# A change to a kernel

A Trainium2 kernel in Tile. Each change is traced through the code before it is run; then its result is given, and at the end why.

## The inputs

From the reference program:

~~~python
D_MODEL = 1024
BATCH = 1
SEQ = 2048
DEPTH = 1
HEAD_DIM = 64
D_MIX = D_MODEL
RG_WIDTH = 3 * D_MIX // 8
HG_WIDTH = 3 * D_MIX // 8
SC_WIDTH = D_MIX - RG_WIDTH - HG_WIDTH
RG_HEADS = RG_WIDTH // HEAD_DIM
HG_HEADS = HG_WIDTH // HEAD_DIM
RG_CONV = 4
SC_CONV = 3
FFN_CONV = 3
RG_C = 8.0
HG_CHUNK = 64
D_FF = 2816
PLE_DIM = 256
EPS = 1e-6
PROJ_SIZES = [RG_WIDTH, RG_WIDTH,
              HG_WIDTH, HG_WIDTH, HG_WIDTH, HG_WIDTH,
              SC_WIDTH, SC_WIDTH, SC_WIDTH]
N_PROJ = sum(PROJ_SIZES)
PROJ_SPLITS = [int(s) for s in np.cumsum(PROJ_SIZES)[:-1]]
kernel_name = 'hymba_style_rglru_hgrn2_shortconv_hybrid'
_drawn_inputs = setup_inputs
def setup_inputs(seed: int = 0) -> dict:
    key = jax.random.key(seed)
    ks = jax.random.split(key, 24)
    n = jax.random.normal
    f32 = jnp.float32
    u = jax.random.uniform(ks[10], (DEPTH, RG_WIDTH), f32, 0.9, 0.999)
    a0 = u ** (1.0 / RG_C)
    rg_lambda = jnp.log(a0) - jnp.log1p(-a0)
    return {
        'x': n(ks[0], (BATCH, SEQ, D_MODEL), f32),
        'p': n(ks[1], (DEPTH, BATCH, SEQ, PLE_DIM), f32),
        'norm_mix_gain': 1.0 + 0.02 * n(ks[2], (DEPTH, D_MODEL), f32),
        'w_in': n(ks[3], (DEPTH, D_MODEL, N_PROJ), f32) * D_MODEL ** -0.5,
        'rg_conv_w': n(ks[4], (DEPTH, RG_CONV, RG_WIDTH), f32) * RG_CONV ** -0.5,
        'rg_conv_b': 0.01 * n(ks[5], (DEPTH, RG_WIDTH), f32),
        'rg_w_r': n(ks[6], (DEPTH, RG_HEADS, HEAD_DIM, HEAD_DIM), f32) * HEAD_DIM ** -0.5,
        'rg_b_r': 0.01 * n(ks[7], (DEPTH, RG_HEADS, HEAD_DIM), f32),
        'rg_w_i': n(ks[8], (DEPTH, RG_HEADS, HEAD_DIM, HEAD_DIM), f32) * HEAD_DIM ** -0.5,
        'rg_b_i': 0.01 * n(ks[9], (DEPTH, RG_HEADS, HEAD_DIM), f32),
        'rg_lambda': rg_lambda,
        'hg_lower_bounds': 0.1 * n(ks[11], (DEPTH, HG_WIDTH), f32),
        'sc_conv_w': n(ks[12], (DEPTH, SC_CONV, SC_WIDTH), f32) * SC_CONV ** -0.5,
        'mix_out_gain': 1.0 + 0.02 * n(ks[13], (DEPTH, D_MIX), f32),
        'w_out': n(ks[14], (DEPTH, D_MIX, D_MODEL), f32) * D_MIX ** -0.5,
        'norm_ffn_gain': 1.0 + 0.02 * n(ks[15], (DEPTH, D_MODEL), f32),
        'ffn_w_up': n(ks[16], (DEPTH, D_MODEL, 2 * D_FF), f32) * D_MODEL ** -0.5,
        'ffn_conv_w': n(ks[17], (DEPTH, FFN_CONV, 2 * D_FF), f32) * FFN_CONV ** -0.5,
        'ffn_w_down': n(ks[18], (DEPTH, D_FF, D_MODEL), f32) * D_FF ** -0.5,
        'ple_w_proj': n(ks[19], (DEPTH, PLE_DIM, D_MODEL), f32) * PLE_DIM ** -0.5,
        'ple_w_gate': n(ks[20], (DEPTH, D_MODEL, D_MODEL), f32) * D_MODEL ** -0.5,
        'final_norm_gain': 1.0 + 0.02 * n(ks[21], (D_MODEL,), f32),
    }
def setup_inputs(seed=0):
    import zlib
    import numpy as np
    out = dict(_drawn_inputs(seed))
    spreads = {}
    factors = {'rg_b_r': 23.712,
     'rg_b_i': 8.0,
     'mix_out_gain': 4.031,
     'norm_ffn_gain': 5.063,
     'final_norm_gain': 7.536}
    for name, (base, spread) in spreads.items():
        noise = np.random.default_rng([zlib.crc32(name.encode()), seed]).standard_normal(out[name].shape)
        drawn = base * np.exp(spread * noise) if base else spread * noise
        out[name] = __import__('jax').numpy.asarray(drawn.astype(out[name].dtype))
    for name, factor in factors.items():
        out[name] = (out[name] * factor).astype(out[name].dtype)
    return out
~~~

## The kernel

This version passes the check below.

~~~python
from contextlib import ExitStack
import numpy as np
import concourse.bass as bass
import concourse.tile as tile
from concourse import mybir
from concourse._compat import with_exitstack
F32 = mybir.dt.float32
F32R = mybir.dt.float32r
I32 = mybir.dt.int32
AF = mybir.ActivationFunctionType
ALU = mybir.AluOpType
AX = mybir.AxisListType
P = 128
SEQ = 2048
NH = 2
TH = SEQ // NH
CH = 512
NC = TH // CH
D = 1024
KD = D // P
DFF = 2816
NJ = DFF // P
PLE = 256
NP = PLE // P
EPS = 1e-6
C = 64
NL = 6
KQ = KD // 2
VCOLS = [("g1", 8), ("g2", 8), ("g3", 8), ("gm", 8), ("rcw", 12), ("rcb", 3), ("rbr", 3), ("rbi", 3),
         ("lam", 3), ("hlb", 3), ("scw", 6), ("fcw", 132)]
VOFF = {}
NV = 0
for _n, _w in VCOLS:
    VOFF[_n] = NV
    NV += _w
KIDENT, KONES, KBLK = 0, 128, 129
NK = 257
@with_exitstack
def trunk(ctx, tc, xT, pT, w_in, w_out, w_up, w_down, w_pp, w_pg, wr_bd, wi_bd, vecs, consts, masks, out):
    nc = tc.nc
    cp = ctx.enter_context(tc.tile_pool(name="cp", bufs=1))
    wp = ctx.enter_context(tc.tile_pool(name="wp", bufs=3))
    bp = ctx.enter_context(tc.tile_pool(name="bp", bufs=40))
    dp = ctx.enter_context(tc.tile_pool(name="dp", bufs=1, space=bass.MemoryType.DRAM))
    sp = ctx.enter_context(tc.tile_pool(name="sp", bufs=4))
    mm = ctx.enter_context(tc.tile_pool(name="mm", bufs=2, space=bass.MemoryType.PSUM))
    sm = ctx.enter_context(tc.tile_pool(name="sm", bufs=4, space=bass.MemoryType.PSUM))
    ACT = nc.scalar.activation
    TT = nc.vector.tensor_tensor
    TS = nc.vector.tensor_scalar
    STT = nc.vector.scalar_tensor_tensor
    MUL, ADD, SUB = ALU.mult, ALU.add, ALU.subtract
    MM = nc.tensor.matmul
    uid = [0]
    last_split = [None, None]
    def nm(s):
        uid[0] += 1
        return f"{s}_{uid[0]}"
    def t4(name="t4", dt=F32):
        return bp.tile([P, TH], dt, tag="b", name=nm(name))
    def split_chunk(src, name, eng=None):
        t = t4(name, F32R)
        split(t[:, :CH], t[:, CH:], src, eng)
        return t
    def t2(name="t2"):
        return sp.tile([P, CH], F32, tag="t2", name=nm(name))
    def ps2(name="ps2"):
        return mm.tile([P, TH], F32, tag="mm", name=nm(name))
    def ps1(n=CH, name="ps1"):
        return sm.tile([P, n], F32, tag="sm", name=nm(name))
    def cks(c):
        return slice(c * CH, (c + 1) * CH)
    pools = {}
    def ftile(name, dt=F32):
        return pools["ff"].tile([P, TH], dt, tag="ff", name=nm(name))
    GROUPS = [[j, j + 1] for j in range(0, NJ, 2)]
    FIRST = 2
    def ple_chunks(last):
        return [(0, CH), (CH, CH // 2), (CH + CH // 2, CH // 2)] if last else [(0, CH), (CH, CH)]
    def kc(w):
        return w.rearrange("p k c -> p (k c)")
    def raw_w(src):
        raw = wp.tile([P, D], F32, tag="wr", name=nm("wr"))
        dst = raw if len(src.shape) == 2 else raw.rearrange("p (a b) -> p a b", b=src.shape[2])
        nc.sync.dma_start(dst, src)
        return raw
    def whole(src, tile_of):
        raw = raw_w(src)
        hi, lo = tile_of("wh", F32R), tile_of("wl", F32R)
        split(hi, lo, raw)
        return hi, lo
    raws = {}
    QS = [slice(0, CH), slice(CH, D)]
    def raw_pair(ab):
        raw = wp.tile([P, D], F32, tag="wr", name=nm("wr"))
        for sl, src in zip(QS, ab):
            nc.sync.dma_start(raw[:, sl], src)
        return raw
    def quarter(j, i, k):
        return kc(w_up[i * NJ + j])[:, QS[k]]
    def raw_q(src):
        raw = pools["ff"].tile([P, CH], F32, tag="q", name=nm("q"), bufs=3)
        dst = raw if len(src.shape) == 2 else raw.rearrange("p (a b) -> p a b", b=src.shape[2])
        nc.sync.dma_start(dst, src)
        return raw
    def one(src):
        t = t4("wt", F32R)
        split(t[:, :CH], t[:, CH:], src)
        return t
    def sums(*key):
        raws[key] = pools["ff"].tile([P, D], F32, tag="s", name=nm("s"), bufs=1)
        return raws[key]
    def up_jobs(hf, j):
        a, b, s = (hf, j, 0), (hf, j, 1), (hf, j, 2)
        def load0():
            raws[a] = raw_pair((quarter(j, 0, 0), quarter(j, 1, 0)))
        def load1():
            raws[b] = raw_pair((quarter(j, 1, 1), quarter(j, 0, 1)))
        def s1():
            t = sums(*s)
            TT(t[:, QS[0]], raws[a][:, QS[1]], raws[b][:, QS[0]], op=ADD)
            TT(t[:, QS[1]], t[:, QS[0]], raws[a][:, QS[0]], op=SUB)
            return one(t[:, QS[0]])
        def s4():
            t = raws[s]
            TT(t[:, QS[0]], raws[b][:, QS[1]], t[:, QS[1]], op=SUB)
            return one(t[:, QS[0]])
        def s3():
            t = raws[s]
            TT(t[:, QS[1]], raws[a][:, QS[0]], raws[a][:, QS[1]], op=SUB)
            return one(t[:, QS[1]])
        if j < FIRST:
            return [(("f", hf, j, 0), load0, lambda: one(raws[a][:, QS[0]])),
                    (("f", hf, j, 1), None, lambda: one(raws[a][:, QS[1]])),
                    (("f", hf, j, 2), load1, lambda: one(raws[b][:, QS[1]])),
                    (("f", hf, j, 3), None, lambda: one(raws[b][:, QS[0]]))]
        return [((1, hf, j), load0, lambda: one(raws[a][:, QS[0]])),
                ((5, hf, j), load1, s1),
                ((6, hf, j), None, lambda: one(raws[s][:, QS[1]])),
                ((2, hf, j), None, lambda: one(raws[b][:, QS[1]])),
                ((3, hf, j), None, s4),
                ((7, hf, j), None, s3)]
    def last_job(hf, j):
        def load():
            raws[hf, j, 3] = raw_q(quarter(j, 1, 1))
        return (4, hf, j), load, lambda: one(raws[hf, j, 3])
    def down_jobs(hf, gi):
        js = GROUPS[gi]
        per = 4 // len(js)
        jobs = []
        for i in range(KD // per):
            def load(i=i):
                src = w_down[i * per : (i + 1) * per, :, js[0] : js[-1] + 1, :].rearrange("m p j c -> p m (j c)")
                raws[hf, gi, "d", i] = raw_q(src)
            jobs.append((("d", hf, gi, i), load, lambda i=i: one(raws[hf, gi, "d", i])))
        return jobs
    IN_UNITS = [9, 6, 12, 15, 10, 7, 13, 16, 11, 8, 14, 0, 3, 1, 4, 2, 5, 20, 22, 18, 21, 23, 19, 17]
    wlist = []
    for hf in range(NH):
        wlist += [(("in", hf, m), lambda m=m: whole(kc(w_in[m]), t4)) for m in IN_UNITS]
        wlist += [(("out", hf, c, m), lambda m=m: whole(kc(w_out[m]), t4)) for c in range(NC) for m in range(KD)]
        firsts = [up_jobs(hf, j) for j in range(FIRST)]
        wlist += [job for i in (0, 2) for jobs in firsts for job in jobs[i : i + 2]]
        for j in range(FIRST, NJ):
            jobs = up_jobs(hf, j)
            if j > FIRST:
                jobs.insert(2, last_job(hf, j - 1))
            wlist += jobs
            if j % 2 == 0 and j < NJ - 2:
                wlist += down_jobs(hf, j // 2 - 1)
        wlist.append(last_job(hf, NJ - 1))
        for gi in range(len(GROUPS) - 2, len(GROUPS)):
            wlist += down_jobs(hf, gi)
        wlist += [(("pg", hf, t, m), lambda m=m: whole(kc(w_pg[m]), t4)) for t in range(len(ple_chunks(hf == NH - 1))) for m in range(KD)]
    wlist = [job if len(job) == 3 else (job[0], None, job[1]) for job in wlist]
    wat = {job[0]: i for i, job in enumerate(wlist)}
    wmade = {}
    wpos = [0, 0]
    def w_upto(n):
        while wpos[1] < min(n, len(wlist)):
            key, _, make = wlist[wpos[1]]
            while wpos[0] <= wpos[1]:
                load = wlist[wpos[0]][1]
                wpos[0] += 1
                if load:
                    load()
            wpos[1] += 1
            wmade[key] = make()
    def w_get(*key, ahead=2, loads=0):
        n = wat[key] + 1 + ahead
        w_upto(n)
        while wpos[0] < min(n + loads, len(wlist)):
            load = wlist[wpos[0]][1]
            wpos[0] += 1
            if load:
                load()
        return wmade.pop(key)
    def w_mlp(*key):
        return w_get(*key, ahead=3, loads=3)
    def split(hi, lo, src, eng=None):
        i = ACT(hi, src, AF.Copy)
        last_split[:] = i, (eng or nc.vector).tensor_tensor(lo, src, hi.bitcast(F32), op=SUB)
    def wsl(w, k):
        return w[0][:, k * P : (k + 1) * P], w[1][:, k * P : (k + 1) * P]
    def mm3(ps, wk, rk, start, stop, **kw):
        MM(ps, wk[0], rk[0], start=start, stop=False, **kw)
        MM(ps, wk[0], rk[1], start=False, stop=False, **kw)
        MM(ps, wk[1], rk[0], start=False, stop=stop, **kw)
    def hsl(t):
        return t[:, :CH], t[:, CH:]
    def proj_gen(ps, w, hs, order=None, k0=0, k1=KD):
        order = order or list(range(KD))
        for i in range(k0, k1):
            k = order[i]
            mm3(ps, wsl(w, k), hsl(hs[k]), i == 0, i == len(order) - 1)
            yield
    def run(g):
        for _ in g:
            pass
    kt = cp.tile([P, KBLK], F32, name="kt")
    ident = kt[:, KIDENT : KIDENT + P]
    onecol = kt[:, KONES : KONES + 1]
    blk = cp.tile([P, P], F32R, name="blk")
    vt = cp.tile([P, NV], F32, name="vt")
    def vec(name, i):
        o = VOFF[name] + i
        return vt[:, o : o + 1]
    epsc = cp.tile([P, 1], F32, name="epsc")
    class Norm:
        def __init__(self):
            self.acc = None
        def add(self, src, eng=None, big=False):
            n = src.shape[-1]
            sq = (t4("sq") if big else t2("sq"))[:, :n]
            ACT(sq, src, AF.Square)
            if self.acc is not None:
                (eng or nc.vector).tensor_tensor(self.acc, self.acc, sq, op=ADD)
            else:
                self.acc = sq
        def rstd(self):
            n = self.acc.shape[-1] // P
            pm = ps1(n, "pm")
            for t in range(n):
                MM(pm[:, t : t + 1], self.acc[:, t * P : (t + 1) * P], onecol, start=True, stop=True)
            v = sp.tile([P, 16], F32, tag="tiny", name=nm("v"), bufs=4)
            m, r, s, u = (v[:, 4 * i : 4 * i + n] for i in range(4))
            TS(m, pm, 1.0 / D, EPS, op0=MUL, op1=ADD)
            ACT(s, m, AF.Sqrt)
            nc.vector.reciprocal(r, s)
            TT(u, r, r, op=MUL)
            TT(u, u, m, op=MUL)
            TS(u, u, -0.5, 1.5, op0=MUL, op1=ADD)
            TT(r, r, u, op=MUL)
            self.r = r
        def bcast(self):
            n = self.r.shape[-1]
            pr = ps1(n * P, name="pr")
            for t in range(n):
                MM(pr[:, t * P : (t + 1) * P], self.r[:, t : t + 1].to_broadcast([P, P]), ident, start=True, stop=True)
            return pr
    def head_norm(y, gain, scale=1.0):
        sq = [t2("sqh") for _ in range(NC)]
        parts = []
        for c in range(NC):
            ACT(sq[c], y[:, cks(c)], AF.Square, scale=scale)
            parts.append(split_chunk(sq[c], "sqp"))
        yield
        yield
        for c in range(NC):
            pm = head_sum(parts[c], "pmh")
            ACT(sq[c], pm, AF.Ln, bias=epsc)
        for c in range(NC):
            ACT(sq[c], sq[c], AF.Exp, scale=-0.5)
            STT(y[:, cks(c)], y[:, cks(c)], gain, sq[c], op0=MUL, op1=MUL)
    def head_sum(parts, name):
        ps = ps1(name=name)
        MM(ps, blk, parts[:, :CH], start=True, stop=False)
        MM(ps, blk, parts[:, CH:], start=False, stop=True)
        return ps
    ms = cp.tile([P, 64], F32, name="ms")
    nc.vector.memset(ms, 0.0)
    lam = vt[:, VOFF["lam"] : VOFF["lam"] + 3]
    c_neg, c_y, c_s, c_s2, c_p, nc8, pc8 = (ms[:, 3 * i : 3 * i + 3] for i in range(7))
    lbw, lbs, hlb, hom = (ms[:, 24 + 3 * i : 27 + 3 * i] for i in range(4))
    g8 = ms[:, 40:43]
    def derived():
        TS(c_neg, lam, -1.0, None, op0=MUL)
        TT(c_y, lam, c_neg, op=ALU.min)
        ACT(c_y, c_y, AF.Exp)
        hl = vt[:, VOFF["hlb"] : VOFF["hlb"] + 3]
        TT(lbw, hl, hl, op=SUB)
        ACT(lbw, lbw, AF.Exp)
        nc.vector.reciprocal(lbs, lbw)
        TT(lbw, lbw, lbs, op=MUL)
        TT(hlb, lbw, lbw, op=SUB)
        TS(hom, hlb, -1.0, 1.0, op0=MUL, op1=ADD)
        TS(c_s, c_y, 2.0, None, op0=ADD)
        nc.vector.reciprocal(c_s2, c_s)
        TT(c_s, c_y, c_s2, op=MUL)
        TT(c_s2, c_s, c_s, op=MUL)
        nc.vector.memset(c_p, 1.0 / 17)
        for i in (15, 13, 11, 9, 7, 5, 3, 1):
            TT(c_p, c_p, c_s2, op=MUL)
            TS(c_p, c_p, 1.0 / i, None, op0=ADD)
        TT(c_p, c_p, c_s, op=MUL)
        TS(c_neg, c_neg, 0.0, None, op0=ALU.max)
        STT(c_p, c_p, 2.0, c_neg, op0=MUL, op1=ADD)
        TS(pc8, c_p, 8.0, None, op0=MUL)
        TS(nc8, c_p, -8.0, None, op0=MUL)
        TS(g8, vt[:, VOFF["gm"] + 3 : VOFF["gm"] + 6], 0.125, None, op0=MUL)
    utail = cp.tile([P, 3, 3], F32, name="utail")
    ctail = cp.tile([P, 2, 2], F32, name="ctail")
    ftail = cp.tile([P, 2 * NJ, 2], F32, name="ftail")
    hcar = cp.tile([P, 3], F32, name="hcar")
    scar = cp.tile([P, 3, C], F32, name="scar")
    def conv(dst, src, taps, bias, tail, first, last):
        n = len(taps)
        if bias is None:
            ACT(dst, src, AF.Copy, scale=taps[0])
        else:
            ACT(dst, src, AF.Identity, scale=taps[0], bias=bias)
        for d in range(1, n):
            STT(dst[:, d:TH], src[:, 0 : TH - d], taps[d], dst[:, d:TH], op0=MUL, op1=ADD)
            if not first:
                STT(dst[:, 0:d], tail[:, n - 1 - d : n - 1], taps[d], dst[:, 0:d], op0=MUL, op1=ADD)
        if not last:
            nc.vector.tensor_copy(tail, src[:, TH - n + 1 : TH])
    def h_apply(dst, xs, gain, pr, pool=()):
        for k in range(KD):
            s = t2("hx")
            STT(s, xs[k], vec(gain, k), pr, op0=MUL, op1=MUL)
            dst[k] = split_chunk(s, "h", nc.gpsimd if k in pool else None)
            yield
    def h_raw(dst, xs, gain, ks):
        for k in ks:
            t = dst[k] = t4("h", F32R)
            ACT(t[:, :CH], xs[k], AF.Copy, scale=vec(gain, k))
            STT(t[:, CH:], xs[k], vec(gain, k), t[:, :CH].bitcast(F32), op0=MUL, op1=SUB)
    def stats_stream(hf, c):
        n = Norm()
        for k in range(KD):
            s = t2("xs")
            nc.gpsimd.dma_start(s, xT[k, :, hf * TH + c * CH : hf * TH + (c + 1) * CH])
            n.add(s)
        n.rstd()
        return n
    nc.vector.memset(epsc, EPS)
    warm = cp.tile([P, 1], F32, name="warm")
    ACT(warm, epsc, AF.Sqrt)
    h = [[None] * KD for _ in range(NC)]
    x0 = [[], []]
    def x_load(xs, hf, c, eng):
        t0 = hf * TH + c * CH
        for k in range(0, KD, 2):
            t = t4("xl")
            eng.dma_start(t.rearrange("p (k t) -> p k t", k=2), xT[k : k + 2, :, t0 : t0 + CH].rearrange("k p t -> p k t"))
            xs += [t[:, :CH], t[:, CH:]]
    nc.sync.dma_start(vt, vecs)
    w_upto(1)
    x_load(x0[0], 0, 0, nc.sync)
    w_upto(2)
    x_load(x0[1], 0, 1, nc.sync)
    nc.sync.dma_start(kt, consts[:, :KBLK])
    norms = [Norm(), Norm()]
    for c in range(NC):
        h_raw(h[c], x0[c], "g1", range(KD))
    nc.vector.memset(hcar, 0.0)
    nc.vector.memset(scar, 0.0)
    for hf in range(NH):
        first, last = hf == 0, hf == NH - 1
        T0 = hf * TH
        mx = tc.alloc_tile_pool(name=f"mx{hf}", bufs=1)
        accs, qzs = [], []
        for i in range(NC):
            t = mx.tile([P, 8, P], F32, name=nm("acc"))
            nc.gpsimd.memset(t, 0.0)
            accs.append(t)
        for i in range(2):
            t = mx.tile([P, 8, 2, C], F32, name=nm("qz"))
            nc.gpsimd.memset(t, 0.0)
            qzs.append(t)
        y = [None] * KD
        z = {}
        rgw = mx.tile([P, 2, 2, 3, P], F32R, name=nm("rgw"))
        mk = mx.tile([P, NL - 1, C], I32, name=nm("mk"))
        def mixer_consts():
            nc.scalar.dma_start(mk, masks)
            for i, src in enumerate((wr_bd, wi_bd)):
                t = t4("rgw")[:, : 3 * P].rearrange("p (a b) -> p a b", b=P)
                nc.scalar.dma_start(t, src)
                split(rgw[:, i, 0], rgw[:, i, 1], t)
        def hg_f(j, ps):
            f, K = t4("f"), t4("K")
            ACT(f, ps, AF.Sigmoid)
            TS(f, f, hom[:, j : j + 1], hlb[:, j : j + 1], op0=MUL, op1=ADD)
            TS(K, f, -1.0, 1.0, op0=MUL, op1=ADD)
            T = t4("T")
            tl = [f]
            o = 0
            for l in range(NL):
                n = TH >> (l + 1)
                src = tl[-1].rearrange("p (n two) -> p n two", two=2)
                dst = T[:, o : o + n]
                TT(dst, src[:, :, 0], src[:, :, 1], op=MUL)
                tl.append(dst)
                o += n
            z["K", j], z["T", j] = K, tl
        def hg_q(j, ps):
            Q, dv = t4("Q"), t4("dv")
            ACT(Q, ps, AF.Silu)
            K, f = z["K", j], z["T", j][0]
            TT(dv, Q, K, op=MUL)
            TT(Q, Q, f, op=MUL)
            parts = [split_chunk(dv[:, cks(c)], "dp") for c in range(NC)]
            Kv, Qv, Fv = (t.rearrange("p (n two) -> p n two", two=2) for t in (K, Q, f))
            e = t2("l0")
            TT(e, Qv[:, :, 1], Kv[:, :, 0], op=MUL)
            parts.append(split_chunk(e, "lp"))
            TT(Qv[:, :, 1], Qv[:, :, 1], Fv[:, :, 0], op=MUL)
            TT(Kv[:, :, 0], Kv[:, :, 0], Fv[:, :, 1], op=MUL)
            z["Q", j], z["dv", j], z["dp", j] = Q, dv, parts
        def hg_v(j, ps):
            v = t4("v")
            ACT(v, ps, AF.Copy)
            z["v", j] = v
        def hg_g(j, ps):
            sg = t4("sg")
            ACT(sg, ps, AF.Silu)
            z["sg", j] = sg
            if y[3 + j] is not None:
                TT(y[3 + j], y[3 + j], sg, op=MUL)
        def rg_u(j, ps):
            u = t4("u")
            conv(u, ps, [vec("rcw", j * 4 + 3 - d) for d in range(4)], vec("rcb", j), utail[:, j, :], first, last)
            z["u", j] = u
            z["up", j] = [split_chunk(u[:, cks(c)], "up") for c in range(NC)]
        def rg_g(j, ps):
            g = t4("ge")
            ACT(g, ps, AF.Gelu_apprx_tanh)
            z["ge", j] = g
        def sc_c(j, ps):
            cc = t4("cc")
            ACT(cc, ps, AF.Copy)
            z["cc", j] = cc
        def sc_v(j, ps):
            cc, yt = z["cc", j], t4("ysc")
            TT(cc, cc, ps, op=MUL)
            conv(yt, cc, [vec("scw", j * 3 + 2 - d) for d in range(3)], None, ctail[:, j, :], first, last)
            z["y", j] = yt
        def sc_b(j, ps):
            TT(z["y", j], z["y", j], ps, op=MUL)
        EVAC = [(9, hg_f), (6, hg_q), (12, hg_v), (15, hg_g), (0, rg_u), (3, rg_g), (20, sc_c), (22, sc_v), (18, sc_b)]
        def evac(m, ps):
            if first:
                t = t4("zr")
                TT(t, ps, rn[0], op=MUL)
                ps = t
            for b0, fn in EVAC:
                if b0 <= m < b0 + (3 if b0 < 18 else 2):
                    fn(m - b0, ps)
        done = [0]
        def gemm():
            ws, pss = [w_get("in", hf, m) for m in IN_UNITS[:2]], [ps2("pz"), ps2("pz")]
            for c in range(NC):
                for i in range(2):
                    yield from proj_gen(pss[i][:, cks(c)], ws[i], h[c])
                    if c == NC - 1:
                        evac(IN_UNITS[i], pss[i])
                        done[0] += 1
            for m in IN_UNITS[2:]:
                w, ps = w_get("in", hf, m), ps2("pz")
                for c in range(NC):
                    yield from proj_gen(ps[:, cks(c)], w, h[c])
                evac(m, ps)
                done[0] += 1
        G = gemm()
        def fill(n):
            for _ in range(n):
                if next(G, 1) == 1:
                    return
        def fill_to(units):
            while done[0] < units and next(G, 1) is None:
                pass
        def weave(chain, units, steps):
            quanta = (units - done[0]) * NC * KD
            i = 0
            for _ in chain:
                i += 1
                fill(max(0, round(quanta * i / steps) - round(quanta * (i - 1) / steps)))
            fill_to(units)
        def hg_chain(j):
            K, Q, dv, v, tl = (z[n, j] for n in ("K", "Q", "dv", "v", "T"))
            parts = z["dp", j]
            Vv, Dv = (t.rearrange("p (n two) -> p n two", two=2) for t in (v, dv))
            e = t2("l0")
            for c in range(NC):
                pd = head_sum(parts[c], "pd")
                STT(dv[:, cks(c)], v[:, cks(c)], 64.0, pd, op0=MUL, op1=MUL)
            pd = head_sum(parts[NC], "pd")
            STT(e, Vv[:, :, 0], 64.0, pd, op0=MUL, op1=MUL)
            TT(Dv[:, :, 1], Dv[:, :, 1], e, op=ADD)
            for l in range(1, NL):
                hb = 1 << l
                n = TH // (2 * hb)
                qz = qzs[l % 2]
                Kv = K.rearrange("p (n two h) -> p n two h", two=2, h=hb)
                Qv = Q.rearrange("p (n two h) -> p n two h", two=2, h=hb)
                Tv = tl[l].rearrange("p (n two) -> p n two", two=2)
                for hd in range(2):
                    rows = slice(hd * C, (hd + 1) * C)
                    ACT(qz[rows, :, hd, :].rearrange("p a (n h) -> p a n h", h=hb),
                        Q[rows, :].rearrange("p (a n two h) -> p a n two h", a=8, two=2, h=hb)[:, :, :, 1, :], AF.Copy)
                TT(Qv[:, :, 1, :], Qv[:, :, 1, :], Tv[:, :, 0:1].to_broadcast([P, n, hb]), op=MUL)
                yield
                pls = []
                for c in range(NC):
                    pl = ps1(name="pl")
                    for t in range(4):
                        tk = c * CH + t * P
                        MM(pl[:, t * P : (t + 1) * P], K[:, tk : tk + P], qz[:, c * 4 + t].rearrange("p a b -> p (a b)"),
                           start=True, stop=True)
                    pls.append(pl)
                TT(Kv[:, :, 0, :], Kv[:, :, 0, :], Tv[:, :, 1:2].to_broadcast([P, n, hb]), op=MUL)
                for c in range(NC):
                    av = accs[c].rearrange("p a (n two h) -> p a n two h", two=2, h=hb)[:, :, :, 1, :]
                    mv = mk[:, l - 1, :].rearrange("p (n h) -> p n h", h=hb)[:, None, :, :].to_broadcast([P, 8, C // hb, hb])
                    nc.vector.copy_predicated(av, mv, pls[c].rearrange("p (a n h) -> p a n h", a=8, h=hb))
            yield
            prevS = scar[:, j, :]
            for c in range(NC):
                vT, kT = t2("vT"), t2("kT")
                for src, dst in ((v, vT), (K, kT)):
                    pt = ps1(name="pt")
                    for t in range(4):
                        tk = c * CH + t * P
                        nc.tensor.transpose(pt[:, t * P : (t + 1) * P], src[:, tk : tk + P], ident)
                    ACT(dst, pt, AF.Copy)
                yield
                pu = [ps1(4 * C, "pu"), ps1(4 * C, "pu")]
                for n in range(8):
                    t, rows = n // 2, slice((n % 2) * C, (n % 2) * C + C)
                    for hd in range(2):
                        cols = slice(t * P + hd * C, t * P + (hd + 1) * C)
                        MM(pu[n % 2][hd * C : (hd + 1) * C, t * C : (t + 1) * C], kT[rows, cols], vT[rows, cols],
                           start=True, stop=True)
                S = mx.tile([P, 8, C], F32, tag="S", name=nm("S"), bufs=2)
                Sin = []
                for n in range(8):
                    Sin.append(prevS)
                    STT(S[:, n, :], prevS, tl[NL][:, c * 8 + n : c * 8 + n + 1],
                        pu[n % 2][:, (n // 2) * C : (n // 2 + 1) * C], op0=MUL, op1=ADD)
                    prevS = S[:, n, :]
                pi = ps1(name="pi")
                for t in range(4):
                    for hd in range(2):
                        MM(pi[hd * C : (hd + 1) * C, t * P : (t + 1) * P], vT[:, t * P + hd * C : t * P + (hd + 1) * C],
                           accs[c][:, t * 2 + hd, :], start=True, stop=True)
                TT(dv[:, cks(c)], dv[:, cks(c)], pi, op=ADD)
                yield
                po = ps1(name="po")
                for n in range(8):
                    for hd in range(2):
                        rows = slice(hd * C, (hd + 1) * C)
                        MM(po[rows, n * C : (n + 1) * C], Sin[n][rows, :],
                           Q[rows, c * CH + n * C : c * CH + (n + 1) * C], start=True, stop=True)
                TT(dv[:, cks(c)], dv[:, cks(c)], po, op=ADD)
            if not last:
                nc.vector.tensor_copy(scar[:, j, :], prevS)
            yield from head_norm(dv, g8[:, j : j + 1], 0.125)
            if ("sg", j) in z:
                TT(dv, dv, z["sg", j], op=MUL)
            y[3 + j] = dv
        def rg_chain(j):
            u = z["u", j]
            parts = z["up", j]
            gates = [t4("r"), t4("ig")]
            for c in range(NC):
                for gi, bname in ((0, "rbr"), (1, "rbi")):
                    pg = ps1(name="pg")
                    mm3(pg, (rgw[:, gi, 0, j], rgw[:, gi, 1, j]), hsl(parts[c]), True, True)
                    ACT(gates[gi][:, cks(c)], pg, AF.Sigmoid, bias=vec(bname, j))
            r, ig = gates
            a = t4("a")
            ACT(a, r, AF.Exp, scale=nc8[:, j : j + 1])
            ACT(r, r, AF.Tanh, scale=pc8[:, j : j + 1])
            TT(u, u, ig, op=MUL)
            yield
            ACT(ig, a, AF.Square)
            STT(r, ig, 1.0, r, op0=ADD, op1=MUL)
            ACT(r, r, AF.Sqrt)
            TT(u, u, r, op=MUL)
            nc.vector.tensor_tensor_scan(u, a, u, 0.0 if first else hcar[:, j : j + 1], op0=MUL, op1=ADD)
            if not last:
                nc.vector.tensor_copy(hcar[:, j : j + 1], u[:, TH - 1 : TH])
            TT(u, u, z["ge", j], op=MUL)
            yield
            yield from head_norm(u, vec("gm", j))
            y[j] = u
        def sc_chain(j):
            yield
            yield from head_norm(z["y", j], vec("gm", 6 + j))
            y[6 + j] = z["y", j]
        order = [3, 4, 0, 1, 2, 6, 7, 5]
        ys = [[None] * KD for _ in range(NC)]
        def ysplit(k):
            for c in range(NC):
                ys[c][k] = split_chunk(y[k][:, cks(c)], "ys")
        if first:
            rn = [t4("rn")]
            fill(KD)
            for c in range(NC):
                for k in range(KD):
                    norms[c].add(x0[c][k], None, True)
                norms[c].rstd()
                fill(6)
                ACT(rn[0][:, cks(c)], norms[c].bcast(), AF.Copy)
            with tc.issue_after(last_split[0].ins), tc.issue_after(last_split[1].ins):
                derived()
            t = t4("blk")[:, :P]
            nc.scalar.dma_start(t, consts[:, KBLK:])
            ACT(blk, t, AF.Copy)
        mixer_consts()
        fill_to(4)
        weave(hg_chain(0), 8, 13)
        weave(hg_chain(1), 11, 13)
        weave(hg_chain(2), 15, 13)
        weave(rg_chain(0), 17, 4)
        weave(rg_chain(1), 19, 4)
        weave(rg_chain(2), 21, 4)
        weave(sc_chain(0), 23, 3)
        for k in order[:6]:
            ysplit(k)
        weave(sc_chain(1), 24, 3)
        ysplit(7)
        mx.release()
        pools["ff"] = ff = tc.alloc_tile_pool(name=f"ff{hf}", bufs=6)
        x = [None] * KD
        xd = [dp.tile([P, TH], F32, name=nm("xd")) for _ in range(KD)]
        def out_evac(c, m, ps, n):
            xr = t2("xr")
            nc.gpsimd.dma_start(xr, xT[m, :, T0 + c * CH : T0 + (c + 1) * CH])
            if c == 0:
                x[m] = t4("x")
            TT(x[m][:, cks(c)], xr, ps, op=ADD)
            n.add(x[m][:, cks(c)])
            if c == NC - 1:
                nc.gpsimd.dma_start(xd[m], x[m])
        X = {i: [None] * KQ for i in range(1, 8)}
        h0, h1 = [], []
        def hx(dst, k, c, pr):
            STT(dst, x[k][:, cks(c)], vec("g2", k), pr, op0=MUL, op1=MUL)
        def h2_first(pr):
            for i in range(KQ):
                t = t4("h0")
                h0.extend([t[:, :CH], t[:, CH:]])
            for k in range(KD):
                hx(h0[k], k, 0, pr)
                X[1 if k < KQ else 2][k % KQ] = split_chunk(h0[k], "h")
                yield
        def h2_second(pr):
            for i in range(KQ):
                t = t4("h1")
                h1.extend([t[:, :CH], t[:, CH:]])
            for q in range(KQ):
                hx(h1[q], q, 1, pr)
                TT(h0[q], h1[q], h0[q], op=SUB)
                X[5][q] = split_chunk(h0[q], "h")
            yield
            for q in range(KQ):
                hx(h1[KQ + q], KQ + q, 1, pr)
                X[3][q] = split_chunk(h1[KQ + q], "h")
            yield
            for q in range(KQ):
                TT(h0[q], h1[KQ + q], h0[q], op=SUB)
                X[6][q] = split_chunk(h0[q], "h")
            yield
            for q in range(KQ):
                TT(h1[q], h1[KQ + q], h1[q], op=SUB)
                X[7][q] = split_chunk(h1[q], "h")
            yield
            for q in range(KQ):
                TT(h0[KQ + q], h0[KQ + q], h0[q], op=SUB)
                X[4][q] = split_chunk(h0[KQ + q], "h")
        norms = [Norm(), Norm()]
        happ = iter(())
        for c in range(NC):
            for m0 in range(0, KD, 2):
                ps = ps2("po2")
                pr2 = [ps[:, cks(0)], ps[:, cks(1)]]
                if c == 0 and m0 == 0:
                    ws = [w_get("out", hf, c, m) for m in range(2)]
                    for i in range(2):
                        run(proj_gen(pr2[i], ws[i], ys[c], order, 0, 6))
                    for i in range(2):
                        run(proj_gen(pr2[i], ws[i], ys[c], order, 6, 7))
                    ysplit(5)
                    for i in range(2):
                        run(proj_gen(pr2[i], ws[i], ys[c], order, 7, 8))
                        out_evac(c, m0 + i, pr2[i], norms[c])
                else:
                    for i in range(2):
                        g = proj_gen(pr2[i], w_get("out", hf, c, m0 + i), ys[c], order)
                        for q, _ in enumerate(g):
                            if q % 4 == 1:
                                next(happ, None)
                        out_evac(c, m0 + i, pr2[i], norms[c])
                        if c == 1 and m0 == 0:
                            if i == 0:
                                norms[0].rstd()
                            else:
                                happ = h2_first(norms[0].bcast())
        run(happ)
        acts = {}
        def prod(ps, w, xs_, start, stop):
            for q in range(KQ):
                mm3(ps, wsl(hsl(w), q), hsl(xs_[q]), start and q == 0, stop and q == KQ - 1, skip_group_check=True)
        C0, C1 = cks(0), cks(1)
        def conv_gu(m, zt):
            t = ftile("gu")
            conv(t, zt, [vec("fcw", m * 3 + 2 - d) for d in range(3)], None, ftail[:, m, :], first, last)
            return t
        zs, post = {}, {}
        def g_conv(j):
            zs[j, "g"] = conv_gu(j, zs[j, 0])
        def g_silu(j):
            g = zs[j, "g"]
            ACT(g, g, AF.Silu)
        def u_conv(j):
            zs[j, "u"] = conv_gu(NJ + j, zs[j, 1])
        def gu_mul(j):
            g = zs[j, "g"]
            TT(g, g, zs[j, "u"], op=MUL)
        def gu_split(j):
            hi, lo = t4("ahi", F32R), t4("alo", F32R)
            split(hi, lo, zs[j, "g"])
            acts[j] = (hi, lo)
        def up_first():
            pairs = range(FIRST)
            w = {}
            sums0 = [[ps1(name="pa"), ps1(name="pa")], None]
            for j in pairs:
                zs[j, 0], zs[j, 1] = ftile("zg"), ftile("zu")
            for j in pairs:
                if j:
                    t = ps2("pbc")
                    sums0[j] = [t[:, C0], t[:, C1]]
                for i in range(2):
                    w[j, i] = w_get("f", hf, j, i)
                    prod(sums0[j][i], w[j, i], X[1], True, False)
                    ACT(zs[j, i][:, C1], sums0[j][i], AF.Copy)
                    if j == 0 and i == 0:
                        norms[1].rstd()
                    if j == 0 and i == 1:
                        h2 = h2_second(norms[1].bcast())
                        next(h2)
            for j in pairs:
                for i in range(2):
                    w[j, 2 + i] = w_get("f", hf, j, 2 + i, ahead=min(2, 3 - 2 * j - i))
                    prod(sums0[j][i], w[j, 2 + i], X[2], False, True)
                    ACT(zs[j, i][:, C0], sums0[j][i], AF.Copy)
                next(h2)
            sums1 = []
            for j in pairs:
                t = ps2("pbc")
                sums1.append([t[:, C0], t[:, C1]])
                for i in range(2):
                    prod(sums1[j][i], w[j, i], X[5], True, False)
            next(h2)
            for j in pairs:
                for i in range(2):
                    prod(sums1[j][i], w[j, 2 + i], X[3], False, True)
                    TT(zs[j, i][:, C1], zs[j, i][:, C1], sums1[j][i], op=ADD)
                if j == 0:
                    g_conv(0)
                    u_conv(0)
                    g_silu(0)
                    gu_mul(0)
                    gu_split(0)
                    run(h2)
                else:
                    g_conv(1)
        banks = {}
        def last_prod(j):
            A, zu = banks.pop(j), zs[j, 1]
            prod(A, w_mlp(4, hf, j), X[4], False, True)
            ACT(zu[:, C0], A, AF.Copy)
        def up(j):
            A, B = ps1(name="pa"), ps1(name="pb")
            banks[j] = A
            zg, zu = zs[j, 0], zs[j, 1] = ftile("zg"), ftile("zu")
            prod(A, w_mlp(1, hf, j), X[1], True, False)
            ACT(zg[:, C0], A, AF.Copy)
            if j % 2 == 0 or j == NJ - 1:
                g_silu(j - 1)
            prod(B, w_mlp(5, hf, j), X[5], True, False)
            ACT(zu[:, C1], B, AF.Copy)
            if j > FIRST:
                last_prod(j - 1)
            u_conv(j - 1)
            prod(A, w_mlp(6, hf, j), X[6], False, False)
            ACT(zg[:, C1], A, AF.Copy)
            gu_mul(j - 1)
            Cc = ps1(name="pc")
            prod(Cc, w_mlp(2, hf, j), X[2], True, True)
            TT(zg[:, C0], zg[:, C0], Cc, op=ADD)
            gu_split(j - 1)
            prod(B, w_mlp(3, hf, j), X[3], False, True)
            TT(zg[:, C1], zg[:, C1], B, op=ADD)
            prod(A, w_mlp(7, hf, j), X[7], False, False)
            TT(zu[:, C1], zu[:, C1], A, op=ADD)
            g_conv(j)
        xs = [[None] * KD for _ in range(NC)]
        def xsplit(c, k):
            xs[c][k] = split_chunk(x[k][:, cks(c)], "xs")
        def down_pair(gi, todo):
            js = GROUPS[gi]
            for m in range(KD):
                if m % 2 == 0:
                    w = w_mlp("d", hf, gi, m // 2)
                ps = ps2("pdn")
                for c in range(NC):
                    for i, j in enumerate(js):
                        mm3(ps[:, cks(c)], wsl(hsl(w), m % 2 * 2 + i), [a[:, cks(c)] for a in acts[j]], i == 0, i == 1)
                st = t4("st")
                ACT(st, ps, AF.Copy)
                nc.gpsimd.dma_start(xd[m], st, accum_op=ADD)
                if m == 0:
                    todo()
        def down_last(gi, todo=None):
            js = GROUPS[gi]
            final = gi == len(GROUPS) - 1
            def tile(m, c, w):
                ps = ps1(name="pdn")
                for i, j in enumerate(js):
                    mm3(ps, wsl(hsl(w), m % 2 * 2 + i), [a[:, cks(c)] for a in acts[j]], i == 0, i == 1)
                TT(x[m][:, cks(c)], x[m][:, cks(c)], ps, op=ADD)
            if not final:
                for m in range(KD):
                    if m % 2 == 0:
                        w = w_mlp("d", hf, gi, m // 2)
                    for c in range(NC):
                        tile(m, c, w)
                    if todo:
                        next(todo, None)
                return
            w = [w_mlp("d", hf, gi, i) for i in range(KD // 2)]
            for c in range(NC):
                for m in range(KD):
                    tile(m, c, w[m // 2])
                    xsplit(c, m)
        def stats_steps():
            for c in range(NC):
                n = Norm()
                for k in range(KD):
                    s = t2("xs")
                    nc.sync.dma_start(s, xT[k, :, T0 + TH + c * CH : T0 + TH + (c + 1) * CH])
                    n.add(s)
                    yield
                n.rstd()
                nstats.append(n)
        up_first()
        nstats = []
        stats = iter(()) if last else stats_steps()
        for j in range(FIRST, NJ):
            up(j)
            next(stats, None)
            if j % 2 == 0 and j < NJ - 2:
                down_pair(j // 2 - 1, lambda: g_silu(j))
        run(stats)
        j = NJ - 1
        for m in range(KD):
            x[m] = t4("x")
            nc.gpsimd.dma_start(x[m], xd[m])
        def last_steps():
            g_silu(j)
            yield
            u_conv(j)
            yield
            yield
            gu_mul(j)
            yield
            gu_split(j)
        last_prod(j)
        down_last(len(GROUPS) - 2, last_steps())
        down_last(len(GROUPS) - 1)
        ff.release()
        pl = tc.alloc_tile_pool(name=f"pl{hf}", bufs=1)
        pws = []
        for i in range(2):
            raw = wp.tile([P, D], F32, tag="wr", name=nm("wr"))
            hi, lo = (pl.tile([P, D], F32R, name=nm("pw")) for _ in range(2))
            nc.sync.dma_start(raw.rearrange("p (m a) -> p m a", m=4), w_pp[4 * i : 4 * i + 4].rearrange("m p k c -> p m (k c)"))
            split(hi, lo, raw)
            pws.append((hi, lo))
        def finish(sl, n, big):
            pr = n.bcast()
            w = sl.stop - sl.start
            for m in range(KD):
                s = (t4("o") if big else pl.tile([P, CH], F32, tag="o", name=nm("o"), bufs=2))[:, :w]
                STT(s, x[m][:, sl], vec("g3", m), pr, op0=MUL, op1=MUL)
                nc.sync.dma_start(out[m, :, T0 + sl.start : T0 + sl.stop], s)
                yield
        hn = [[None] * KD for _ in range(NC)]
        todo = iter(())
        before = None
        chunks = ple_chunks(last)
        for ci, (t0, n) in enumerate(chunks):
            c, o = t0 // CH, t0 % CH
            sl = slice(t0, t0 + n)
            raw, phi, plo = t4("pr"), t4("ph", F32R), t4("pl", F32R)
            nc.sync.dma_start(raw[:, : NP * n].rearrange("p (k t) -> p k t", k=NP),
                              pT[:, :, T0 + t0 : T0 + t0 + n].rearrange("k p t -> p k t"))
            split(phi[:, : NP * n], plo[:, : NP * n], raw[:, : NP * n])
            if ci == 1 and not last:
                xn = [[], []]
                for i in range(NC):
                    x_load(xn[i], hf + 1, i, nc.gpsimd)
                h0 = h_apply(hn[0], xn[0], "g1", nstats[0].bcast(), (1, 3, 5, 7))
            norm = Norm()
            for m in range(KD):
                pp = ps1(n, name="pp")
                for k in range(NP):
                    wk = [a[:, ((m % 4) * NP + k) * P : ((m % 4) * NP + k + 1) * P] for a in pws[m // 4]]
                    mm3(pp, wk, (phi[:, k * n : (k + 1) * n], plo[:, k * n : (k + 1) * n]), k == 0, k == NP - 1)
                ps = ps2("pgt")[:, :n]
                w = w_get("pg", hf, ci, m)
                for k in range(KD):
                    t = xs[c][k]
                    mm3(ps, wsl(w, k), (t[:, o : o + n], t[:, CH + o : CH + o + n]), k == 0, k == KD - 1)
                    if k % 4 == 1:
                        next(todo, None)
                g = t2("g")[:, :n]
                ACT(g, ps, AF.Sigmoid)
                TT(g, g, pp, op=MUL)
                TT(x[m][:, sl], x[m][:, sl], g, op=ADD)
                norm.add(x[m][:, sl])
                if ci and m == (1 if n < CH else 0):
                    before[1].rstd()
                if ci and m == (3 if n < CH else 1):
                    run(todo)
                    todo = finish(*before, last and ci > 1)
                    if not last:
                        todo = zip(todo, h0)
            before = (sl, norm)
        run(todo)
        if not last:
            run(h_apply(hn[1], xn[1], "g1", nstats[1].bcast(), (1, 3, 5, 7)))
        before[1].rstd()
        run(finish(*before, last))
        pl.release()
        h = hn
def _tiles(w, nk):
    k, m = w.shape
    return np.ascontiguousarray(w.reshape(nk, P, m // P, P).transpose(2, 1, 0, 3))
def _cols(v):
    return v.reshape(-1, P).T
def _consts():
    k = np.zeros((P, NK), np.float32)
    k[:, KIDENT : KIDENT + P] = np.eye(P)
    k[:, KONES] = 1.0
    for i in range(2):
        k[i * 64 : i * 64 + 64, KBLK + i * 64 : KBLK + i * 64 + 64] = 1.0 / 64
    s = np.arange(P)[:, None]
    mk = np.zeros((P, NL - 1, C), np.int32)
    for l in range(1, NL):
        hb = 1 << l
        i = np.arange(C)[None, :]
        t = (i // hb) * 2 * hb + hb + i % hb
        mk[:, l - 1, :] = (s // (2 * hb) == t // (2 * hb)) & (s % (2 * hb) < hb)
    return k, mk
def kernel(**inputs):
    import concourse.bacc as _bacc
    from concourse.bass_utils import run_bass_kernel_spmd as _run
    a = {k: np.asarray(v) for k, v in inputs.items()}
    def blockdiag(w):
        o = np.zeros((P, 3, P), np.float32)
        for i in range(6):
            r = (i % 2) * 64
            o[r : r + 64, i // 2, r : r + 64] = w[0, i]
        return o
    def taps(w):
        n, c = w.shape
        return w.reshape(n, c // P, P).transpose(2, 1, 0).reshape(P, -1)
    parts = {
        "g1": _cols(a["norm_mix_gain"][0]), "g2": _cols(a["norm_ffn_gain"][0]), "g3": _cols(a["final_norm_gain"]),
        "gm": _cols(a["mix_out_gain"][0]), "rcw": taps(a["rg_conv_w"][0]), "rcb": _cols(a["rg_conv_b"][0]),
        "rbr": _cols(a["rg_b_r"][0].reshape(-1)), "rbi": _cols(a["rg_b_i"][0].reshape(-1)),
        "lam": _cols(a["rg_lambda"][0]), "hlb": _cols(a["hg_lower_bounds"][0]), "scw": taps(a["sc_conv_w"][0]),
        "fcw": taps(a["ffn_conv_w"][0]),
    }
    consts, masks = _consts()
    arrs = [
        ("xT", np.ascontiguousarray(a["x"][0].T).reshape(KD, P, SEQ)),
        ("pT", np.ascontiguousarray(a["p"][0, 0].T).reshape(NP, P, SEQ)),
        ("w_in", _tiles(a["w_in"][0], KD)),
        ("w_out", _tiles(a["w_out"][0], KD)),
        ("w_up", _tiles(a["ffn_w_up"][0], KD)),
        ("w_down", _tiles(a["ffn_w_down"][0], NJ)),
        ("w_pp", _tiles(a["ple_w_proj"][0], NP)),
        ("w_pg", _tiles(a["ple_w_gate"][0], KD)),
        ("wr_bd", blockdiag(a["rg_w_r"])),
        ("wi_bd", blockdiag(a["rg_w_i"])),
        ("vecs", np.ascontiguousarray(np.concatenate([parts[n] for n, _ in VCOLS], 1))),
        ("consts", consts),
        ("masks", masks),
    ]
    nc = _bacc.Bacc("TRN2", target_bir_lowering=False, num_devices=1, dynamic_dma_scratch_size=1024)
    arrays, args = {}, []
    for n, v in arrs:
        arrays["in_" + n] = v
        args.append(nc.dram_tensor("in_" + n, v.shape, mybir.dt.from_np(v.dtype), kind="ExternalInput").ap())
    args.append(nc.dram_tensor("out_y", (KD, P, SEQ), F32, kind="ExternalOutput").ap())
    with tile.TileContext(nc) as tc:
        trunk(tc, *args)
    r = _run(nc, [arrays], core_ids=[0])
    o = r.results[0]["out_y"]
    return np.ascontiguousarray(o.reshape(D, SEQ).T).reshape(1, SEQ, D)
~~~

## The check

Each version is built for the chip and then run in the instruction-level simulator with its race detector on. The run must end, and the outputs must be finite and agree with the reference within bounds. A version can fail by a data race, a semaphore race, a deadlock, NaN or inf, wrong values, a read of memory that it has not written, or a refusal by the build. The simulator fills memory that was never written with NaN and refuses most reads of bytes that still belong to an earlier tile. Tile gives a tile its slot at its first write; tiles of one tag take their slots in the order in which the code first writes them, while other ready work may be reordered; a deadlock over slots is found when the kernel is built.

## Change 1, to the kernel above

~~~diff
--- before.py
+++ after.py
@@ -362,8 +362,9 @@
     x_load(x0[1], 0, 1, nc.sync)
     nc.sync.dma_start(kt, consts[:, :KBLK])
     norms = [Norm(), Norm()]
-    for c in range(NC):
-        h_raw(h[c], x0[c], "g1", range(KD))
+    h_raw(h[0], x0[0], "g1", range(KD))
+    w_upto(3)
+    h_raw(h[1], x0[1], "g1", range(KD))
     nc.vector.memset(hcar, 0.0)
     nc.vector.memset(scar, 0.0)
     for hf in range(NH):
@@ -453,25 +454,31 @@
         def evac(m, ps):
             if first:
                 t = t4("zr")
-                TT(t, ps, rn[0], op=MUL)
+                for c in range(NC):
+                    TT(t[:, cks(c)], ps[c], rn[:, cks(c)], op=MUL)
                 ps = t
             for b0, fn in EVAC:
                 if b0 <= m < b0 + (3 if b0 < 18 else 2):
                     fn(m - b0, ps)
         done = [0]
         def gemm():
-            ws, pss = [w_get("in", hf, m) for m in IN_UNITS[:2]], [ps2("pz"), ps2("pz")]
-            for c in range(NC):
-                for i in range(2):
-                    yield from proj_gen(pss[i][:, cks(c)], ws[i], h[c])
-                    if c == NC - 1:
-                        evac(IN_UNITS[i], pss[i])
-                        done[0] += 1
-            for m in IN_UNITS[2:]:
+            n = 0
+            if first:
+                n = 3
+                ws = [w_get("in", hf, m, ahead=1) for m in IN_UNITS[:n]]
+                pss = [ps2("pz"), ps2("pz")]
+                pss = [[t[:, cks(c)] for c in range(NC)] for t in pss] + [[ps1(name="pz"), ps1(name="pz")]]
+                for c in range(NC):
+                    for i in range(n):
+                        yield from proj_gen(pss[i][c], ws[i], h[c])
+                        if c == NC - 1:
+                            evac(IN_UNITS[i], pss[i])
+                            done[0] += 1
+            for m in IN_UNITS[n:]:
                 w, ps = w_get("in", hf, m), ps2("pz")
                 for c in range(NC):
                     yield from proj_gen(ps[:, cks(c)], w, h[c])
-                evac(m, ps)
+                evac(m, [ps[:, cks(c)] for c in range(NC)] if first else ps)
                 done[0] += 1
         G = gemm()
         def fill(n):
@@ -606,14 +613,17 @@
             for c in range(NC):
                 ys[c][k] = split_chunk(y[k][:, cks(c)], "ys")
         if first:
-            rn = [t4("rn")]
-            fill(KD)
+            rn = t4("rn")
+            fill(2)
             for c in range(NC):
                 for k in range(KD):
                     norms[c].add(x0[c][k], None, True)
+            fill(24)
+            for c in range(NC):
                 norms[c].rstd()
-                fill(6)
-                ACT(rn[0][:, cks(c)], norms[c].bcast(), AF.Copy)
+                fill(3)
+                ACT(rn[:, cks(c)], norms[c].bcast(), AF.Copy)
+                fill(1)
             with tc.issue_after(last_split[0].ins), tc.issue_after(last_split[1].ins):
                 derived()
             t = t4("blk")[:, :P]
~~~

### Trace

1. The diff, in order.
 - `h_raw(h[0]...)`, `w_upto(3)`, `h_raw(h[1]...)`: the third weight unit is made between the two h halves; tags "wr" (3 slots) and "b" (40 slots).
 - `evac`: in the first half, `ps` is a list of two [128, 512] pieces, and `rn` is a tile instead of a list.
 - `gemm`: in the first half three units interleave. Two sit in "mm" tiles and the third in two "sm" tiles of one bank each. The second half takes every unit in the plain loop.
 - The `if first:` block: the fills become 2, 24, and per chunk 3 and 1; the norm adds of both chunks precede both `rstd` calls.

2. The weights. `w_upto(1)`, `w_upto(2)` and `w_upto(3)` make units 9, 6 and 12. Inside `gemm`, `w_get(..., ahead=1)` on the third gives n = 2 + 1 + 1 = 4, so a fourth is made, giving eight "b" weight tiles. Each raw tile has its last reads in its own `split`, so three "wr" slots rotate. Nothing pops a key twice, since `IN_UNITS[n:]` starts at index 3.

3. Does everything fit the 40 "b" slots up to the norms? There are 8 xl tiles (four `x_load` pairs per chunk), 16 h tiles and 8 weight tiles: 32. The remaining 8 serve the `sq` tiles. Each chunk keeps its first `sq` as `acc`, and the other seven end at their add. No cycle appears there: an add waits only on its own Square and the accumulator.

4. PSUM space. "mm" is 2 tiles × 2 banks and "sm" is 4 tiles × 1 bank, 8 banks in all. The third unit's first "sm" piece is first written at quantum 17, then `pm` and `pr` per chunk, and its second piece at quantum 41. The long-held piece leaves three slots for pm/pr, which are freed by the `TS` and the `ACT` that read them. That order does not exhaust four slots. Each piece is its own bank, and `start=True` occurs once per piece, so no group clears another's bits.

5. Shapes in `evac`. `ps[c]` is [128, 512], `rn[:, cks(c)]` is [128, 512] and `t[:, cks(c)]` matches. One PSUM input plus one SBUF input on VectorE is legal; the Trainium skill allows at most one PSUM tensor input. In the second half `evac` gets the whole tile and skips the multiply.

6. Is `rn` written before each `evac` reads it? The order depends on the quanta, so they are counted. `proj_gen` yields after each of its 8 contraction steps. With n = 3 the generator yields:
 - c=0, units 0, 1, 2: yields 1–8, 9–16, 17–24.
 - c=1, unit 0: yields 25–32.
 - After yield 32 the next resumption ends that `proj_gen`, sees `c == NC - 1`, and calls `evac(IN_UNITS[0], pss[0])` before producing yield 33.

7. Now the fills, in program order. `fill` performs n resumptions, as each yield is None.
 - `fill(2)`: total 2.
 - `fill(24)`: total 26.
 - c=0: `norms[0].rstd()`, `fill(3)`: 29. Then `ACT(rn[:, cks(0)], ...)` writes columns 0–511, and `fill(1)`: 30.
 - c=1: `norms[1].rstd()`, `fill(3)`: resumptions 31, 32, 33.
 - Only after that comes `ACT(rn[:, cks(1)], ...)`.

 Resumption 33 is inside the last `fill(3)`, so `evac(9)` is emitted before the second half of `rn` is written.

8. What does that evac read? `for c in range(NC): TT(t[:, cks(c)], ps[c], rn[:, cks(c)], op=MUL)`. For c=0 it reads columns 0–511, already written. For c=1 it reads columns 512–1023, which no earlier line writes. Dependencies follow program order, so the later ACT is placed after this read as a write-after-read; nothing can make the read wait for it.

9. Could an earlier line fill those columns? `rn = t4("rn")` writes nothing, and there is no memset. In the older code the first evac came at resumption 25, while the fills there totalled 8 + 6 + 6 = 20 before the last `rn` write; here the matching figures are 33 and 33, one resumption too many.

10. What lies in the bytes? `rn` gets its slot at its first write, the ACT on columns 0–511, after 32 long-lived tiles and 16 `sq` tiles have gone through the 40 slots. If the slot served an xl tile before, the upper 2 KiB per partition still belongs to that earlier tile and the read is refused. If the slot is fresh, the columns were never written and hold NaN. Which slot is chosen rests with the allocator, whose policy is not printed. Both cases are a read of bytes this tile never received.

11. Does that read create a cycle instead? The TT needs `pss[0]`, done at quantum 32, and the lower half of `rn`. The later ACT needs `pr`, from `norms[1].bcast()`, and this TT. Neither waits on the other in a ring, so the program proceeds to the read.

12. Remaining places. `derived()` and the `blk` load follow 34 resumptions; `done[0]` is 1 there, and `fill_to(4)` finishes the rest. `weave` starts at 4 done, as before. Evacs of units 6 and 12 come at resumptions 41 and 49, after both halves of `rn` are written. Only the first unit is affected.

13. Weighing. The early read in step 8 follows from program order alone, so it holds on every schedule, and no other fault was found. The version is expected to fail on a read of `rn[:, 512:1024]` before any write; NaN on the way is the second reading if the slot happens to be fresh and only the value is noticed.

Verdict before the run: it reads memory that it has not written, or goes out of bounds (chance of passing: 3 in 100).

### Result

The version read memory that it had not written, or went out of bounds.

~~~text
RuntimeError: Attempt to read data for sbuf tensor rn_40_188 (id: 56) accessed memory that's uninitialized
~~~

## Trying a fix

Steps 7 and 8 found this: the message names `rn_40_188`, the tile `rn`, read while uninitialized, and resumption 33 lies before the second `ACT(rn[:, cks(1)], ...)`. A repair must also keep that resumption after `derived()`, since `hg_f` reads `hom` and `hlb`. Shortening `fill(24)` by two supplies both.

~~~diff
--- before.py
+++ after.py
@@ -619,5 +619,5 @@
                 for k in range(KD):
                     norms[c].add(x0[c][k], None, True)
-            fill(24)
+            fill(22)
             for c in range(NC):
                 norms[c].rstd()
~~~

The totals become 2, 24, 27, 28, 31 and 32. Both halves of `rn` are written by 31, and `derived()` follows 32, so resumption 33 and its evac come only in `fill_to(4)`. Removing just one resumption would have left `hg_f` reading the zeros of `ms`. The remaining risk is a slot shortage in "b" or "sm"; the live counts stay below 40 and 4, so a pass is likely. Chance of passing: 90 in 100.

The patched version passed the check.

The run confirms that `fill(22)` cures the refused read; the patched version was not run on a chip. It gives up two quanta queued between the norm adds and `norms[0].rstd()`. The ordering against `derived()` was tested by no run alone. "Live counts stay below 40" is wrong: 32 tiles plus `sq` tiles can fill all 40.

## Why change 1 failed

The rule comes from the code and the message: a read is emitted where the generator reaches it, and Tile orders accesses by that program order. A later write cannot feed an earlier read. Before the change the fills ended at 20, short of the first evac at 25.

A chip would be harmed (not run): the product for unit 9 would take stale bytes for 512 of the first half's 1024 tokens.

The trace in hindsight. Steps 6 to 8 decided it, and their counts hold. Step 10 left the slot's history open, as the allocator is not printed; the message settles that the bytes counted as uninitialized and that the read was refused, not which slot it was. Step 12 placed `derived()` after 34 resumptions but did not tie it to `hom` and `hlb`, which the evac in step 6 reads through `hg_f`. That second early read, of zeros from the `memset` of `ms`, would have raised no uninitialized message. The patched version ends the fills at 32 and closes both.

To carry over. When a generator that emits consumers is interleaved with `fill(n)` calls, count resumptions up to the first consumer and to the last write of everything it reads; code after a `yield` runs only on the next resumption.
